# A change to a kernel

A Trainium2 kernel in raw Bass. Each change is traced through the code before it is run; then its result is given, and at the end why.

## The inputs

From the reference program:

~~~python
D_MODEL = 1024
BATCH = 1
SEQ = 256
DEPTH = 1
DEC_BATCH = 8
DEC_SEQ = 8
PAST_LEN = 2048
PAGE_SIZE = 128
D_CONV = D_MODEL // 2
CONV_WIDTH = 3
D_POOL = D_MODEL // 2
POOL_WINDOWS = (2, 4, 8, 16)
N_POOL_GROUPS = len(POOL_WINDOWS)
POOL_GROUP = D_POOL // N_POOL_GROUPS
POOL_HIST = max(POOL_WINDOWS) - 1
D_IN_PROJ = 3 * D_CONV + D_POOL + 2 * D_MODEL
SPLITS = [D_CONV, 2 * D_CONV, 3 * D_CONV, 3 * D_CONV + D_POOL, 3 * D_CONV + D_POOL + D_MODEL]
N_EXPERTS = 32
TOP_K = 4
D_EXPERT = D_MODEL
SWIGLU_LIMIT = 7.0
SWIGLU_ALPHA = 1.702
MOE_BLOCK = 128
LN_EPS = 1e-5
DEEPNORM_ALPHA = (2 * DEPTH) ** 0.25
DEEPNORM_BETA = (8 * DEPTH) ** -0.25
kernel_name = "hybrid_conv_pool_moe_decode_step"
_drawn_inputs = setup_inputs
def setup_inputs(seed: int = 0) -> dict:
    key = jax.random.key(seed)
    ks = jax.random.split(key, 26)
    def nrm(k, shape, scale):
        return jax.random.normal(k, shape, jnp.float32) * scale
    L, D, E, F = DEPTH, D_MODEL, N_EXPERTS, D_EXPERT
    return {
        "x_prompt": nrm(ks[0], (BATCH, SEQ, D), 1.0),
        "x_sample": nrm(ks[1], (DEC_BATCH, DEC_SEQ, D), 1.0),
        "c_prompt": nrm(ks[2], (BATCH, D), 1.0),
        "c_sample": nrm(ks[3], (DEC_BATCH, D), 1.0),
        "state_conv": nrm(ks[4], (L, DEC_BATCH, CONV_WIDTH - 1, D_CONV), 1.0),
        "state_pool": nrm(ks[5], (L, DEC_BATCH, POOL_HIST, D_POOL), 1.0),
        "w_ada": nrm(ks[6], (L, D, 6 * D), 0.5 * D ** -0.5),
        "b_ada": nrm(ks[7], (L, 6 * D), 0.02),
        "w_in": nrm(ks[8], (L, D, D_IN_PROJ), D ** -0.5),
        "conv_w": nrm(ks[9], (L, CONV_WIDTH, D_CONV), CONV_WIDTH ** -0.5),
        "w_out_a": nrm(ks[10], (L, D_CONV, D), D_CONV ** -0.5),
        "w_pool": nrm(ks[11], (L, N_POOL_GROUPS, POOL_GROUP, POOL_GROUP), POOL_GROUP ** -0.5),
        "ls_pool": 1.0 + nrm(ks[12], (L, D_POOL), 0.02),
        "w_out_b": nrm(ks[13], (L, D_POOL, D), D_POOL ** -0.5),
        "w_o": nrm(ks[14], (L, D, D), DEEPNORM_BETA * D ** -0.5),
        "ln1_g": 1.0 + nrm(ks[15], (L, D), 0.02),
        "ln1_b": nrm(ks[16], (L, D), 0.02),
        "w_router": nrm(ks[17], (L, D, E), D ** -0.5),
        "b_router": nrm(ks[18], (L, E), 0.01),
        "w_up": nrm(ks[19], (L, E, D, 2 * F), D ** -0.5),
        "b_up": nrm(ks[20], (L, E, 2 * F), 0.02),
        "w_down": nrm(ks[21], (L, E, F, D), DEEPNORM_BETA * F ** -0.5),
        "b_down": nrm(ks[22], (L, E, D), 0.02),
        "ln2_g": 1.0 + nrm(ks[23], (L, D), 0.02),
        "ln2_b": nrm(ks[24], (L, D), 0.02),
    }
def setup_inputs(seed=0):
    import zlib
    import numpy as np
    out = dict(_drawn_inputs(seed))
    spreads = {}
    factors = {'ls_pool': 33.834,
     'b_router': 26.016,
     'b_up': 26.596,
     'b_down': 42.538,
     'ln2_g': 24.454,
     'ln2_b': 23.958,
     'ln1_g': 2.679,
     'state_conv': 4.571,
     'ln1_b': 5.989}
    for name, (base, spread) in spreads.items():
        noise = np.random.default_rng([zlib.crc32(name.encode()), seed]).standard_normal(out[name].shape)
        drawn = base * np.exp(spread * noise) if base else spread * noise
        out[name] = __import__('jax').numpy.asarray(drawn.astype(out[name].dtype))
    for name, factor in factors.items():
        out[name] = (out[name] * factor).astype(out[name].dtype)
    return out
~~~

## The kernel

This version passes the check below. Parts that the changes do not touch are left out, as marked.

~~~python
from contextlib import ExitStack
import numpy as np
import concourse.bass as bass
from concourse import mybir
F32 = mybir.dt.float32
BF16 = mybir.dt.bfloat16
I32 = mybir.dt.int32
U32 = mybir.dt.uint32
ALU = mybir.AluOpType
ACT = mybir.ActivationFunctionType
AX_X = mybir.AxisListType.X
P = 128
D = 1024
DC = 512
KC = D // P
NP_TOK = 256
NSEQ, TSEQ = 8, 8
NS_TOK = NSEQ * TSEQ
NT = NP_TOK + NS_TOK
ROWS = (P, P, NS_TOK)
NC_ROWS = 1 + NSEQ
HIST_C, HIST_P = 2, 15
WINDOWS = (2, 4, 8, 16)
E = 32
TOPK = 4
SLOTS = 64
MAXR = -(-NT // SLOTS)
# ... lines 28 to 30 left out
ALPHA = 2.0 ** 0.25
C_ID, C_TRI, C_ONE, C_TRI1, C_IOTA, C_INV = 0, 128, 256, 384, 416, 736
C_SEL = C_INV + 4 * HIST_P
C_N = C_SEL + E
RING = 6
CH = 4096
EXPERT_CHUNKS = 6
FRONT_CHUNKS = 24
FRONT = (
    ["c_T", "chan_T"] + ["ada0", "mod_T"] + [f"x_T{k}" for k in range(KC)] + ["conv_hist_T", "pool_hist_T"]
    + [f"proj{m}" for m in (4, 5, 6, 7, 8, 9, 10, 11, 0, 1, 2, 3, 12, 13, 14, 15)]
    + [f"proj{m}" for m in range(16, 32)]
# ... lines 43 to 50 stand in the diff
PER_ROUND = [1, 1, 1, 1, 2, 1, 3, 2]
def front_place(name):
    n = FRONT.index(name)
    return n % 8, n // 8
def front_uses(bank):
    return len([n for n in range(len(FRONT)) if n % 8 == bank])
def program(nc, a, o):
    ctx = ExitStack()
    with ctx:
        def sb(name, shape, dt=F32):
            return ctx.enter_context(nc.sbuf_tensor(name, shape, dt))
        def sem(name):
            return ctx.enter_context(nc.semaphore(name))
        ring = sb("ring", [P, RING, CH])
        front = sb("front", [P, 18720])
        hx = sb("hx", [P, 3, D])
        tail_rows = sb("tail_rows", [P, 4 * D])
        const = sb("const", [P, C_N])
        small = sb("small", [P, 700])
        table = sb("table", [1, 192], I32)
        top_index = sb("top_index", [P, 3, 8], U32)
        mod_rows = nc.dram_tensor("mod_rows", [NC_ROWS, 6 * D], F32)
        bank = [ctx.enter_context(nc.psum_tensor(f"bank{b}", [P, 512], F32)) for b in range(8)]
        def region(t, at, *shape):
            n = int(np.prod(shape))
            v = t[:, at:at + n]
            if len(shape) == 2:
                return v.rearrange("p (a b) -> p a b", a=shape[0])
            if len(shape) == 3:
                return v.rearrange("p (a b c) -> p a b c", a=shape[0], b=shape[1])
            return v
        ident = const[:, C_ID:C_ID + P]
# ... lines 83 to 97 left out
        yg_T = region(front, 10852, 4, NT)
        ga_T = region(front, 12132, KC, NT)
        gb_T = region(front, 14692, KC, NT)
        sum_p = region(front, 17252, 2, HIST_P + NP_TOK)
        sum_s = region(front, 17800, 2, NSEQ, HIST_P + TSEQ)
        keep_s = region(front, 18168, 4, NSEQ, HIST_C)
        keep_ps = region(front, 18232, 4, NSEQ, HIST_P)
        c_rows = region(front, 12132, D)
        chan_rows = region(front, 13156, P)
        conv_hist = region(front, 10852, DC)
        pool_hist = region(front, 11364, DC)
        mod = region(tail_rows, 0, 3, 512)
        b_ada_rows = region(tail_rows, 1536, 3, 512)
        sg_c = region(small, 0, KC, NC_ROWS)
        sc_T = region(small, 72, KC, NC_ROWS)
        chan = region(small, 144, 16)
# ... lines 114 to 119 stand in the diff
        S_gate = region(front, 6664, 3, P)
        x_rows = region(front, 7048, 512)
        up_sel = region(front, 7560, SLOTS // 2).bitcast(BF16)
        glu = region(front, 8292, 2, 256)
        lin = region(front, 8804, 2, 256)
        sig = region(front, 9316, 2, 256)
        act_rows = region(front, 9828, 512)
        act_T = region(front, 10340, 4, P)
        x_T = region(front, 10852, 4, P)
        P_gate = region(front, 11364, NT)
# ... lines 130 to 135 stand in the diff
        mod_T = region(front, 17252 - 0, 4, P)
        stats = region(front, 17252, 12)
        aggr = region(front, 17264, 2)
# ... lines 139 to 144 stand in the diff
        mask = region(front, 17416, 3, E)
        eq = region(front, 17512, 3, E)
        gate = region(front, 17608, 3, E)
        gsum = region(front, 17704, 3)
        rank = region(front, 17707, 3, E)
# ... lines 150 to 154 left out
        bank_full = [sem(f"bank_full{b}") for b in range(8)]
        bank_free = [sem(f"bank_free{b}") for b in range(8)]
        chunk_landed = [sem(f"chunk_landed{s}") for s in range(RING)]
        chunk_used = [sem(f"chunk_used{s}") for s in range(RING)]
        const_landed = sem("const_landed")
        rows_landed = sem("rows_landed")
        x_landed = sem("x_landed")
        hist_landed = sem("hist_landed")
        bada_landed = sem("bada_landed")
# ... lines 164 to 169 left out
        out_stored = sem("out_stored")
# ... lines 171 to 173 left out
        diff_ready = sem("diff_ready")
        conv_ready = sem("conv_ready")
        v_ready = sem("v_ready")
        keep_ready = sem("keep_ready")
# ... lines 178 to 183 stand in the diff
        passed_ready = sem("passed_ready")
        table_ready = sem("table_ready")
        parts_step = sem("parts_step")
        b_up_ready = sem("b_up_ready")
# ... lines 188 to 201 left out
        y_ready = sem("y_ready")
        block = ctx.enter_context(nc.Block())
        def front_slot(n):
            return n % RING
        def expert_slot(c):
            return (c + 2) % RING
        def landed_before(s):
            return len([n for n in range(FRONT_CHUNKS) if n % RING == s])
        def last_result(n):
            if n in (3, 15, 19):
# ... lines 212 to 218 stand in the diff
            if last_result(n) is None:
                s = n % RING
                eng.wait_ge(chunk_used[s], len([m for m in range(n + 1) if m % RING == s and last_result(m) is None]))
            else:
# ... lines 223 to 225 left out
        IN_CHUNK, OUTA_CHUNK, OUTB_CHUNK, O_CHUNK = 4, 20, 21, 22
        def wait_full(eng, name):
            b, n = front_place(name)
            eng.wait_ge(bank_full[b], n + 1)
            return bank[b]
        def wait_read(eng, name):
            b, n = front_place(name)
            eng.wait_ge(bank_free[b], n + 1)
        @block.sync
        def _(sp):
            w_ada = a["w_ada"][0].rearrange("(k p) n -> p k n", p=P)
            w_in = a["w_in"][0].rearrange("(k p) n -> p k n", p=P)
            def front_chunk(n, src, shape):
                s = front_slot(n)
                if n >= RING:
# ... lines 241 to 251 stand in the diff
                                w_ada[:, 2 * i:2 * i + 2, third * 2048:(third + 1) * 2048], (2, 2048))
            front_chunk(OUTA_CHUNK, a["w_out_a"][0].rearrange("(k p) n -> p k n", p=P), (4, D))
            front_chunk(OUTB_CHUNK, a["w_out_b"][0].rearrange("(k p) n -> p k n", p=P), (4, D))
            for i in range(2):
                front_chunk(O_CHUNK + i, a["w_o"][0, i * 512:(i + 1) * 512, :].rearrange("(k p) n -> p k n", p=P),
                            (4, D))
            wait_chunk_read(sp, 18)
            wait_chunk_read(sp, 19)
            sp.wait_ge(mod_stored, 16 * 12)
            sp.dma_start(ring[:, 0, 0:3 * D], mod_rows[0, 2 * D:5 * D].partition_broadcast(P)).then_inc(norm1_landed, 16)
            sp.dma_start(ring[:, 0, 3 * D:], a["ln1_g"][0].partition_broadcast(P)).then_inc(norm1_landed, 16)
            for s in range(NSEQ):
                sp.dma_start(ring[TSEQ * s:TSEQ * (s + 1), 1, 0:3 * D],
                             mod_rows[1 + s, 2 * D:5 * D].partition_broadcast(TSEQ)).then_inc(norm1_landed, 16)
            sp.dma_start(ring[:, 1, 3 * D:], a["ln1_b"][0].partition_broadcast(P)).then_inc(norm1_landed, 16)
            def expert_chunk(c, e):
                s = expert_slot(c)
                if c < 4:
                    j, half = divmod(c, 2)
                    for g in range(2):
                        src = a["w_up"][0][:, half * 512:(half + 1) * 512, g * D + j * 512:g * D + (j + 1) * 512]
                        sp.dma_start(ring[:, s, g * 2048:(g + 1) * 2048].rearrange("p (k m) -> p k m", k=4),
                                     src.rearrange("e (k p) m -> p e k m", p=P)[:, e]).then_inc(chunk_landed[s], 16)
                else:
                    src = a["w_down"][0][:, (c - 4) * 512:(c - 3) * 512, :].rearrange("e (k p) m -> p e k m", p=P)
                    sp.dma_start(ring[:, s, :].rearrange("p (k m) -> p k m", k=4), src[:, e]).then_inc(chunk_landed[s], 16)
            for c in range(EXPERT_CHUNKS):
                if expert_slot(c) < 2:
                    sp.wait_ge(v_ready, 3)
                else:
                    wait_chunk_read(sp, 18 + expert_slot(c))
                expert_chunk(c, 0)
            sp.wait_ge(table_ready, 1)
            ends_with = {1: B_UP[0], 3: B_UP[1], 5: B_DOWN}
            with sp.Fori(1, E) as e:
                rounds_done = sp.value_load(table[0:1, bass.ds(e + 127, 1)], min_val=1, max_val=52)
                for c in range(EXPERT_CHUNKS):
                    if c in ends_with:
                        b = ends_with[c]
                        sp.wait_ge(bank_full[b], rounds_done + front_uses(b))
                    else:
                        s = expert_slot(c)
                        sp.wait_ge(chunk_used[s], rounds_done + used_before(s))
# ... lines 295 to 312 stand in the diff
            rows = ((o["conv_p"][0, 0], 2, 0), (o["conv_s"][0].rearrange("s t d -> (s t) d"), 16, 1),
                    (o["pool_p"][0, 0], 15, 2), (o["pool_s"][0].rearrange("s t d -> (s t) d"), 120, 3))
            for dst, n, i in rows:
                pool.dma_start(dst, state_rows[0:n, i, :]).then_inc(out_stored, 16)
            for n in range(3):
                wait_read(pool, f"ada{n}")
                for q in range(4):
                    pool.dma_start(mod_rows[:, n * 2048 + q * 512:n * 2048 + (q + 1) * 512],
                                   mod[32 * q:32 * q + NC_ROWS, n, :]).then_inc(mod_stored, 16)
            wait_full(pool, "pool3")
            pool.dma_start(w_router, a["w_router"][0].rearrange("(k p) e -> p k e", p=P)).then_inc(router_landed, 16)
            pool.dma_start(b_router, a["b_router"][0].partition_broadcast(P)).then_inc(router_landed, 16)
            pool.wait_ge(mod_stored, 16 * 12)
            pool.dma_start(tail_rows[:, 0:D], mod_rows[0, 5 * D:].partition_broadcast(P)).then_inc(tail_landed, 16)
            for s in range(NSEQ):
                pool.dma_start(tail_rows[TSEQ * s:TSEQ * (s + 1), D:2 * D],
                               mod_rows[1 + s, 5 * D:].partition_broadcast(TSEQ)).then_inc(tail_landed, 16)
            pool.dma_start(tail_rows[:, 2 * D:3 * D], a["ln2_g"][0].partition_broadcast(P)).then_inc(tail_landed, 16)
            pool.dma_start(tail_rows[:, 3 * D:], a["ln2_b"][0].partition_broadcast(P)).then_inc(tail_landed, 16)
            wait_full(pool, "state_ps")
            pool.wait_ge(conv_ready, 4)
            for q in range(3):
                pool.dma_start(b_up_rows[32 * q:32 * q + E, :], a["b_up"][0]).then_inc(bias_landed, 16)
            done = [0]
            def part(ins):
                done[0] += 1
                ins.then_inc(parts_step, 1)
                pool.wait_ge(parts_step, done[0])
            part(pool.memset(b_up_parts, 0.0))
            pool.wait_ge(bias_landed, 48)
            for q in range(3):
                rows, parts = b_up_rows[32 * q:32 * q + E, :], b_up_parts[32 * q:32 * q + E, :]
                for i in range(q):
                    part(pool.tensor_copy(parts, rows))
                    part(pool.tensor_tensor(rows, rows, parts, ALU.subtract))
                part(pool.tensor_copy(parts, rows))
# ... lines 349 to 358 stand in the diff
            mm = nc.tensor.matmul
            def take(name):
                b, n = front_place(name)
                if n:
                    pe.wait_ge(bank_free[b], n)
                return bank[b]
            def done(name, ins):
                ins.then_inc(bank_full[front_place(name)[0]], 1)
            def chunk(n):
                s = front_slot(n)
                pe.wait_ge(chunk_landed[s], 16 * (n // RING + 1))
                return ring[:, s, :]
            pe.wait_ge(const_landed, 16)
            pe.wait_ge(rows_landed, 64)
            ps = take("c_T")
            for k in range(KC):
# ... lines 375 to 379 left out
            def ada(third):
                ps = take(f"ada{third}")
                for i in range(4):
# ... lines 383 to 388 left out
                    if i < 3:
                        last.then_inc(chunk_used[front_slot(ADA_CHUNK[third] + i)], 1)
# ... lines 391 to 398 left out
            pe.wait_ge(x_landed, 32)
# ... lines 400 to 405 left out
            pe.wait_ge(hist_landed, 32)
# ... lines 407 to 433 left out
            for name, r, piece in pieces:
# ... lines 435 to 437 left out
                done(name, last)
# ... lines 439 to 442 left out
            for m in range(8):
                ps = take(f"out_a{m}")
                for k in range(4):
                    last = mm(ps[:, 0:NT], w[:, k, m * P:(m + 1) * P], y_in_T[:, k, :], start=k == 0, stop=k == 3)
                done(f"out_a{m}", last)
            for g in range(4):
                wait_read(pe, f"pool{g}")
            w = chunk(OUTB_CHUNK).rearrange("p (k m) -> p k m", k=4)
            for m in range(8):
                ps = take(f"out_b{m}")
                for k in range(4):
# ... lines 454 to 487 stand in the diff
                for i in range(t + 1):
                    lhs = tri if i == t else ones
                    last = mm(ps[0:ROWS[t], t * E:(t + 1) * E], lhs[0:ROWS[i], 0:ROWS[t]], mask[0:ROWS[i], i, :],
                              start=i == 0, stop=i == t)
            done("rank", last)
            ps = take("counts")
            for t in range(3):
                last = mm(ps[0:E, 0:1], mask[0:ROWS[t], t, :], ones[0:ROWS[t], 0:1], start=t == 0, stop=t == 2)
            done("counts", last)
            pe.wait_ge(rounds_ready, 1)
            ps = take("bounds")
            done("bounds", mm(ps[0:E, 0:1], tri_incl[0:E, :], rounds[0:E, :], start=True, stop=True))
            pe.wait_ge(passed_ready, 1)
            ps = take("table")
            mm(ps[0:1, 0:NROUND], ones[0:E, 0:1], passed[0:E, :], start=True, stop=True)
            mm(ps[0:1, NROUND:2 * NROUND], rounds[0:E, :], passed[0:E, :], start=True, stop=True)
# ... lines 504 to 510 left out
            def gather(n, x_rows_read=None):
# ... lines 512 to 518 left out
                last.then_inc(bank_full[B_X], 1)
            def x_transposes(n, xT_read=None):
# ... lines 521 to 525 left out
                last.then_inc(bank_full[B_XT], 1)
            def combine(n, pieces):
                for i in pieces:
# ... lines 529 to 532 left out
                    pe.wait_ge(bank_free[b], front_uses(b) + PER_ROUND[b] * n + COMBINE_BANKS[:i].count(b))
# ... lines 534 to 540 left out
                    last.then_inc(bank_full[b], 1)
            pe.wait_ge(table_ready, 1)
            G = pe.value_load(table[0:1, 159:160], min_val=1, max_val=52)
            gather(0)
            x_transposes(0)
            pe.wait_ge(b_up_ready, 1)
            with pe.Fori(0, G) as g:
                e = pe.value_load(table[0:1, bass.ds(g, 1)], min_val=0, max_val=E - 1)
                for j in range(2):
                    b = B_UP[j]
                    pe.wait_ge(bank_free[b], g + front_uses(b))
                    if j == 0:
                        pe.wait_ge(sel_ready, g + 1)
                    for h in range(2):
                        at = j * 512 + h * 256
# ... lines 556 to 559 left out
                    for k in range(KC):
# ... lines 561 to 567 left out
                        if k == 3:
                            last.then_inc(chunk_used[s], 1)
                    last.then_inc(bank_full[b], 1)
# ... lines 571 to 576 left out
                last.then_inc(bank_full[B_T], 1)
# ... lines 578 to 584 left out
                last.then_inc(bank_full[B_T], 1)
                for k in range(KC):
# ... lines 587 to 593 left out
                    if k == 3:
                        last.then_inc(chunk_used[s], 1)
                last.then_inc(bank_full[B_DOWN], 1)
            combine(G, range(5))
        @block.scalar
        def _(act):
            AF = nc.scalar.activation
            def free(name, ins):
                ins.then_inc(bank_free[front_place(name)[0]], 1)
            ps = wait_full(act, "c_T")
            AF(sg_c, ps[:, 0:KC * NC_ROWS].rearrange("p (k b) -> p k b", k=KC), ACT.Sigmoid).then_inc(c_sig_ready, 1)
            for m in (4, 5, 6, 7):
                ps = wait_full(act, f"proj{m}")
                free(f"proj{m}", AF(c_T[:, m - 4, :], ps[:, 0:NT], ACT.Copy))
            for m in range(4):
                ps = wait_full(act, f"proj{m}")
                free(f"proj{m}", AF(b_T[:, m, :], ps[:, 0:NT], ACT.Copy))
            for m in range(16, 32):
                ps = wait_full(act, f"proj{m}")
                dst = ga_T if m < 24 else gb_T
                free(f"proj{m}", AF(dst[:, (m - 16) % 8, :], ps[:, 0:NT], ACT.Sigmoid))
# ... lines 615 to 629 stand in the diff
                act.wait_ge(bank_full[B_X], front_uses(B_X) + n + 1)
                AF(x_rows[:, :], bank[B_X][:, :], ACT.Copy).then_inc(x_rows_ready, 1)
            def xT_copy(n):
                act.wait_ge(bank_full[B_XT], front_uses(B_XT) + n + 1)
                AF(x_T[:, :, :], bank[B_XT][:, :].rearrange("p (q s) -> p q s", q=4), ACT.Copy).then_inc(xT_ready, 1)
            act.wait_ge(table_ready, 1)
            G = act.value_load(table[0:1, 159:160], min_val=1, max_val=52)
            x_copy(0)
            xT_copy(0)
            with act.Fori(0, G) as g:
                for j in range(2):
                    act.wait_ge(glu_ready, 2 * g + j + 1)
                    AF(sig[:, j, :], glu[:, j, :], ACT.Sigmoid, scale=SWISH).then_inc(sig_ready, 1)
                x_copy(g + 1)
                act.wait_ge(bank_full[B_T], front_uses(B_T) + 2 * g + 1)
                AF(act_T[:, :, :], bank[B_T][:, :].rearrange("p (q s) -> p q s", q=4), ACT.Copy).then_inc(actT_ready, 1)
                xT_copy(g + 1)
                act.wait_ge(bank_full[B_T], front_uses(B_T) + 2 * g + 2)
                AF(P_gate[0:SLOTS, :], bank[B_T][0:SLOTS, 0:NT], ACT.Copy).then_inc(Pg_ready, 1)
# ... lines 649 to 656 stand in the diff
            steps = [0]
            origin = [0]
            step_sem = [dve_step]
            def step(ins):
                steps[0] += 1
                ins.then_inc(step_sem[0], 1)
                dve.wait_ge(step_sem[0], origin[0] + steps[0])
            def signal(ins, sem, value):
                ins.then_inc(sem, 1)
                dve.wait_ge(sem, value)
            def free(name, ins):
                b, n = front_place(name)
                signal(ins, bank_free[b], n + 1)
            TS, TT, STT = v.tensor_scalar, v.tensor_tensor, v.scalar_tensor_tensor
# ... lines 671 to 678 left out
            dve.wait_ge(bada_landed, 64)
            def ada(third):
                ps = wait_full(dve, f"ada{third}")
                for q in range(4):
                    r = slice(32 * q, 32 * q + NC_ROWS)
                    ins = TT(mod[r, third, :], ps[r, :], b_ada_rows[r, third, :], ALU.add)
# ... lines 685 to 731 left out
            for b in range(4):
# ... lines 733 to 737 left out
                for j in (1, 2):
                    step(STT(yp, z_p[:, b, j:j + NP_TOK], tap(j), yp, ALU.mult, ALU.add))
                    step(STT(ys, z_s[:, b, :, j:j + TSEQ], tap(j), ys, ALU.mult, ALU.add))
                signal(TT(y_in_T[:, b, :], y_in_T[:, b, :], b_T[:, b, :], ALU.mult), conv_ready, b + 1)
            for g in range(4):
                ps = wait_full(dve, f"pool{g}")
                free(f"pool{g}", TS(yg_T[:, g, :], ps[:, 0:NT], chan[:, 12 + g:13 + g], None, ALU.mult))
            ada(1)
            ada(2)
            for m in range(KC):
                ps = wait_full(dve, f"out_a{m}")
                wait_read(dve, f"proj{16 + m}")
                free(f"out_a{m}", TT(ga_T[:, m, :], ga_T[:, m, :], ps[:, 0:NT], ALU.mult))
            for m in range(KC):
                ps = wait_full(dve, f"out_b{m}")
                wait_read(dve, f"proj{24 + m}")
                step(TT(gb_T[:, m, :], gb_T[:, m, :], ps[:, 0:NT], ALU.mult))
# ... lines 755 to 761 stand in the diff
                step(v.bn_aggr(aggr[0:r, :], stats[0:r, :]))
                normed[0] += 1
# ... lines 764 to 801 stand in the diff
            by_e = lambda t: t.to_broadcast([P, 3, E])
            experts = iota[:, 0:E].unsqueeze(1).to_broadcast([P, 3, E])
            signal(TT(eq, L, by_e(top[:, :, 0:1]), ALU.subtract), logit_ready, 1)
            step(TT(mask, experts, by_e(top_f[:, :, 0:1]), ALU.is_equal))
            dve.wait_ge(exp_ready, 1)
            for k in range(1, TOPK):
                step(TT(eq, experts, by_e(top_f[:, :, k:k + 1]), ALU.is_equal))
                ins = TT(mask, mask, eq, ALU.add)
                step(ins) if k < TOPK - 1 else signal(ins, mask_ready, 1)
            step(TT(gate, gate, mask, ALU.mult))
            step(v.reduce_sum(gsum, gate, AX_X))
            step(v.reciprocal(gsum, gsum))
            signal(TT(gate, gate, by_e(gsum.unsqueeze(2)), ALU.mult), softmax_ready, 1)
            ps = wait_full(dve, "rank")
            step(v.memset(rank, -1.0))
            for t in range(3):
                r = ROWS[t]
                ins = STT(rank[0:r, t, :], ps[0:r, t * E:(t + 1) * E], 1.0, mask[0:r, t, :], ALU.add, ALU.mult)
# ... lines 820 to 822 left out
            ps = wait_full(dve, "counts")
            free("counts", v.tensor_copy(count[0:E, :], ps[0:E, 0:1]))
            step(TS(rounds[0:E, :], count[0:E, :], float(SLOTS), 1.0, ALU.is_gt, ALU.add))
            for i in range(2, MAXR):
                ins = STT(rounds[0:E, :], count[0:E, :], float(i * SLOTS), rounds[0:E, :], ALU.is_gt, ALU.add)
                step(ins) if i < MAXR - 1 else signal(ins, rounds_ready, 1)
            ps = wait_full(dve, "bounds")
            free("bounds", v.tensor_copy(bound[0:E, :], ps[0:E, 0:1]))
            signal(TS(passed[0:E, :], iota[0:E, 0:NROUND], bound[0:E, :], None, ALU.is_ge), passed_ready, 1)
            ps = wait_full(dve, "table")
# ... lines 833 to 835 left out
            free("table", v.tensor_copy(table[0:1, 2 * NROUND:2 * NROUND + E], ps[0:1, 2 * NROUND:2 * NROUND + E]))
# ... lines 837 to 839 left out
            ps = wait_full(dve, "gate_T")
            free("gate_T", v.tensor_copy(P_gate[0:E, :], ps[0:E, 0:NT]))
# ... lines 842 to 845 left out
            G = dve.value_load(table[0:1, 159:160], min_val=1, max_val=52)
# ... lines 847 to 854 left out
            def add_up(n):
                used = {6: 0, 7: 0}
                for i, b in enumerate(COMBINE_BANKS):
                    used[b] += 1
                    value = front_uses(b) + PER_ROUND[b] * n + used[b]
                    dve.wait_ge(bank_full[b], value)
                    signal(TT(Y[:, i, :], Y[:, i, :], bank[b][:, :], ALU.add), bank_free[b], value)
# ... lines 862 to 867 left out
            with dve.Fori(0, G) as g:
                steps[0] = 0
                origin[0] = g * PER_LOOP + before
                e = dve.value_load(table[0:1, bass.ds(g + 1, 1)], min_val=0, max_val=E - 1)
                base = dve.value_load(table[0:1, bass.ds(g + NROUND + 1, 1)], min_val=0, max_val=(MAXR - 1) * SLOTS)
                dve.wait_ge(bank_full[B_X], g + front_uses(B_X) + 1)
                one_hots(g + 1, e, base)
                for j in range(2):
                    b = B_UP[j]
                    dve.wait_ge(bank_full[b], g + front_uses(b) + 1)
                    signal(TS(glu[:, j, :], bank[b][:, 0:256], LIMIT, None, ALU.min), glu_ready, 2 * g + j + 1)
                    signal(TS(lin[:, j, :], bank[b][:, 256:512], -LIMIT, LIMIT, ALU.max, ALU.min), bank_free[b],
                           g + front_uses(b) + 1)
                    step(STT(lin[:, j, :], lin[:, j, :], 1.0, glu[:, j, :], ALU.add, ALU.mult))
                    dve.wait_ge(sig_ready, 2 * g + j + 1)
                    signal(TT(act_rows[:, j * 256:(j + 1) * 256], lin[:, j, :], sig[:, j, :], ALU.mult), act_ready, 2 * g + j + 1)
                select_bias(g + 1, e)
                add_up(g)
# ... lines 886 to 904 stand in the diff
OUTPUTS = {"y_p": (1, NP_TOK, D), "y_s": (NSEQ, TSEQ, D), "conv_p": (1, 1, HIST_C, DC), "pool_p": (1, 1, HIST_P, DC),
           "conv_s": (1, NSEQ, HIST_C, DC), "pool_s": (1, NSEQ, HIST_P, DC)}
def constants():
    c = np.zeros((P, C_N), np.float32)
# ... lines 909 to 911 left out
    c[:, C_TRI1:C_TRI1 + E] = np.triu(np.ones((P, E)))
    c[:, C_IOTA:C_IOTA + NT] = np.arange(NT)
    for g, w in enumerate(WINDOWS):
        c[:, C_INV + g * HIST_P:C_INV + (g + 1) * HIST_P] = 1.0 / np.minimum(w, np.arange(HIST_P) + 1)
    for q in range(3):
        c[32 * q:32 * q + E, C_SEL:C_SEL + E] = np.eye(E)
# ... lines 918 to 929 left out
~~~

## The check

Each version is built for the chip and then run in the instruction-level simulator with its race detector on. The run must end, and the outputs must be finite and agree with the reference within bounds. A version can fail by a data race, a semaphore race, a deadlock, NaN or inf, wrong values, a read of memory that it has not written, or a refusal by the build. The simulator fills memory that was never written with NaN and refuses most reads of bytes that still belong to an earlier tile. The race detector takes semaphore waits and drains, with what follows from them, as order. Queue order serves between TensorE's matmuls and transposes, except in the row-tile case below; on another engine it does not order a compute instruction's write after an earlier compute instruction's read, whatever the distance. It also counts as data races, when nothing orders them, two engines on one PSUM bank and 32-partition quadrant, reads included; two matmuls from different row tiles of one tiling mode into one bank and quadrant; and two Pool instructions in which different Q7 cores both read or both write the same 16 partitions, the cores being counted from each operand's start partition. A wait on an engine's compute instruction covers its earlier compute instructions. Most reads of SBUF or PSUM bytes last written under another tensor's name are refused, padding included.

## Change 1, to the kernel above

~~~diff
--- before.py
+++ after.py
@@ -43,8 +43,8 @@
     + [f"pool{g}" for g in range(4)]
     + ["state_cp", "state_cs", "state_pp", "state_ps"] + ["ada1", "ada2"]
     + [f"out_a{m}" for m in range(8)] + [f"out_b{m}" for m in range(8)]
-    + [f"o{t}{h}" for t in range(3) for h in range(2)]
-    + [f"v_T{k}" for k in range(KC)] + ["logits", "rank", "counts", "bounds", "table", "gate_T"]
+    + ["o00", "o01", "o10", "o11", "v_T00", "v_T01", "o2", "logits0", "v_T10", "v_T11", "logits1", "v_T20", "v_T21",
+       "logits2", "rank", "counts", "bounds", "table", "gate_T"]
 )
 B_UP, B_X, B_DOWN, B_T, B_XT, B_C = (0, 1), 2, 3, 4, 5, (6, 7)
 COMBINE_BANKS = (6, 7, 6, 7, 6)
@@ -114,6 +114,7 @@
         state_rows = region(front, 0, 4, DC)
         V = region(front, 0, 3, D)
         b_up_rows = region(front, 3072, 2 * D)
+        norm1_rows = region(front, 3072, 2, D)
         b_up_parts = region(front, 5120, D).bitcast(BF16)
         v_T = region(front, 8292, KC, NT)
         S = region(front, 6472, 3, SLOTS)
@@ -130,6 +131,7 @@
         O_rows = region(front, 11684, 2, 512)
         Y = region(front, 14692, 5, 512)
         y2_rows = region(front, 12708, 512)
+        Y_2 = region(front, 13220, 512)
         w_pool = region(small, 160, 4, P)
         w_router = region(small, 160, KC, E)
         b_router = region(small, 672 - 256, E)
@@ -139,6 +141,7 @@
         rstd = region(front, 17266, 1)
         ln_rows = region(front, 10852, D)
         rstd2 = region(front, 17267, 1)
+        shift = region(front, 17268, 1)
         L = region(front, 17272, 3, E)
         top = region(front, 17368, 3, 8)
         top_f = region(front, 17392, 3, 8)
@@ -178,6 +181,12 @@
         logit_ready = sem("logit_ready")
         var_ready = sem("var_ready")
         sqrt_ready = sem("sqrt_ready")
+        rstd_ready = sem("rstd_ready")
+        row_normed = sem("row_normed")
+        o2_moved = sem("o2_moved")
+        norm1_again = sem("norm1_again")
+        h_step = sem("h_step")
+        h_ready = sem("h_ready")
         exp_ready = sem("exp_ready")
         mask_ready = sem("mask_ready")
         rounds_ready = sem("rounds_ready")
@@ -212,7 +221,7 @@
                 return f"ada{(3, 15, 19).index(n)}"
             if 4 <= n < 12:
                 return f"proj{4 * IN_ORDER[n - 4] + 3}"
-            return {20: "out_a7", 21: "out_b7", 23: "o21"}.get(n)
+            return {20: "out_a7", 21: "out_b7", 23: "o2"}.get(n)
         def used_before(s):
             return len([n for n in range(FRONT_CHUNKS) if n % RING == s and last_result(n) is None])
         def wait_chunk_read(eng, n):
@@ -241,11 +250,26 @@
                     wait_chunk_read(sp, n - RING)
                 dst = ring[:, s, :].rearrange("p (a b) -> p a b", a=shape[0])
                 sp.dma_start(dst, src).then_inc(chunk_landed[s], 16)
+            sp.dma_start(const[:, :], a["const"]).then_inc(const_landed, 16)
+            sp.dma_start(c_rows[0:1, :], a["c_prompt"]).then_inc(rows_landed, 16)
+            sp.dma_start(c_rows[1:NC_ROWS, :], a["c_sample"]).then_inc(rows_landed, 16)
+            sp.dma_start(chan_rows[0:12, :], a["conv_w"][0].rearrange("j (b i) -> (j b) i", i=P)).then_inc(rows_landed, 16)
+            sp.dma_start(chan_rows[12:16, :], a["ls_pool"][0].rearrange("(b i) -> b i", i=P)).then_inc(rows_landed, 16)
             for i in range(4):
                 front_chunk(ADA_CHUNK[0] + i, w_ada[:, 2 * i:2 * i + 2, 0:2048], (2, 2048))
+                if i == 0:
+                    for q in range(4):
+                        src = a["b_ada"][0].rearrange("(n q m) -> n q m", n=3, q=4)[:, q, :]
+                        sp.dma_start(b_ada_rows[32 * q:32 * q + NC_ROWS, :, :], src.partition_broadcast(NC_ROWS)).then_inc(bada_landed, 16)
+                if i == 1:
+                    sp.dma_start(hx[:, 0:2, :], a["x_prompt"][0].rearrange("(t p) d -> p t d", p=P)).then_inc(x_landed, 16)
+                    sp.dma_start(hx[0:NS_TOK, 2, :], a["x_sample"].rearrange("s t d -> (s t) d")).then_inc(x_landed, 16)
             for i in range(8):
                 m = IN_ORDER[i]
                 front_chunk(IN_CHUNK + i, w_in[:, :, m * 512:(m + 1) * 512], (8, 512))
+                if i == 1:
+                    sp.dma_start(conv_hist[0:NSEQ * HIST_C, :], a["state_conv"][0].rearrange("s t d -> (s t) d")).then_inc(hist_landed, 16)
+                    sp.dma_start(pool_hist[0:NSEQ * HIST_P, :], a["state_pool"][0].rearrange("s t d -> (s t) d")).then_inc(hist_landed, 16)
             for third in (1, 2):
                 for i in range(4):
                     front_chunk(ADA_CHUNK[third] + i,
@@ -295,18 +319,6 @@
                     expert_chunk(c, e)
         @block.gpsimd
         def _(pool):
-            pool.dma_start(const[:, :], a["const"]).then_inc(const_landed, 16)
-            pool.dma_start(c_rows[0:1, :], a["c_prompt"]).then_inc(rows_landed, 16)
-            pool.dma_start(c_rows[1:NC_ROWS, :], a["c_sample"]).then_inc(rows_landed, 16)
-            pool.dma_start(chan_rows[0:12, :], a["conv_w"][0].rearrange("j (b i) -> (j b) i", i=P)).then_inc(rows_landed, 16)
-            pool.dma_start(chan_rows[12:16, :], a["ls_pool"][0].rearrange("(b i) -> b i", i=P)).then_inc(rows_landed, 16)
-            for q in range(4):
-                src = a["b_ada"][0].rearrange("(n q m) -> n q m", n=3, q=4)[:, q, :]
-                pool.dma_start(b_ada_rows[32 * q:32 * q + NC_ROWS, :, :], src.partition_broadcast(NC_ROWS)).then_inc(bada_landed, 16)
-            pool.dma_start(hx[:, 0:2, :], a["x_prompt"][0].rearrange("(t p) d -> p t d", p=P)).then_inc(x_landed, 16)
-            pool.dma_start(hx[0:NS_TOK, 2, :], a["x_sample"].rearrange("s t d -> (s t) d")).then_inc(x_landed, 16)
-            pool.dma_start(conv_hist[0:NSEQ * HIST_C, :], a["state_conv"][0].rearrange("s t d -> (s t) d")).then_inc(hist_landed, 16)
-            pool.dma_start(pool_hist[0:NSEQ * HIST_P, :], a["state_pool"][0].rearrange("s t d -> (s t) d")).then_inc(hist_landed, 16)
             pool.dma_start(w_pool, a["w_pool"][0].rearrange("g c d -> c g d")).then_inc(pool_w_landed, 16)
             for name in ("state_cp", "state_cs", "state_pp", "state_ps"):
                 wait_read(pool, name)
@@ -349,10 +361,30 @@
             pool.memset(b_up_rows[0:1, 0:1], 0.0).then_inc(b_up_ready, 1)
             pool.wait_ge(O_cleared, 1)
             pool.dma_start(O_rows[0:E, :, :], a["b_down"][0].rearrange("e (h m) -> e h m", h=2)).then_inc(b_down_landed, 16)
+            pool.wait_ge(b_up_ready, 1)
+            pool.dma_start(norm1_rows[:, 0, :], a["ln1_g"][0].partition_broadcast(P)).then_inc(norm1_again, 16)
+            pool.dma_start(norm1_rows[:, 1, :], a["ln1_b"][0].partition_broadcast(P)).then_inc(norm1_again, 16)
+            pool.wait_ge(norm1_again, 32)
+            for t in range(3):
+                r = ROWS[t]
+                row = hx[0:r, t, :]
+                pool.wait_ge(v_ready, t + 1)
+                pool.tensor_tensor(row, row, norm1_rows[0:r, 0, :], ALU.mult).then_inc(h_step, 1)
+                pool.wait_ge(h_step, 2 * t + 1)
+                pool.tensor_tensor(row, row, norm1_rows[0:r, 1, :], ALU.add).then_inc(h_step, 1)
+                pool.wait_ge(h_step, 2 * t + 2)
+                pool.tensor_scalar(row, row, ALPHA, 1.0, ALU.mult, ALU.mult).then_inc(h_ready, 1)
             outs = (o["y_p"][0, 0:P], o["y_p"][0, P:2 * P], o["y_s"].rearrange("s t d -> (s t) d"))
-            for t in range(3):
-                pool.wait_ge(y_ready, t + 1)
-                pool.dma_start(outs[t], V[0:ROWS[t], t, :]).then_inc(out_stored, 16)
+            for t in range(2):
+                row = V[:, t, :]
+                pool.wait_ge(row_normed, 4 + t)
+                pool.tensor_tensor(row, row, tail_rows[:, 2 * D:3 * D], ALU.mult).then_inc(h_step, 1)
+                pool.wait_ge(h_step, 7 + 2 * t)
+                pool.tensor_tensor(row, row, tail_rows[:, 3 * D:], ALU.add).then_inc(h_step, 1)
+                pool.wait_ge(h_step, 8 + 2 * t)
+                pool.dma_start(outs[t], row).then_inc(out_stored, 16)
+            pool.wait_ge(y_ready, 1)
+            pool.dma_start(outs[2], V[0:NS_TOK, 2, :]).then_inc(out_stored, 16)
             pool.wait_ge(out_stored, 16 * 7)
         @block.tensor
         def _(pe):
@@ -454,34 +486,46 @@
                     last = mm(ps[:, 0:NT], w[:, k, m * P:(m + 1) * P], yg_T[:, k, :], start=k == 0, stop=k == 3)
                 done(f"out_b{m}", last)
             wo = [chunk(O_CHUNK + i).rearrange("p (k m) -> p k m", k=4) for i in range(2)]
-            for t in range(3):
-                r = ROWS[t]
+            for t in range(2):
                 for h in range(2):
                     ps = take(f"o{t}{h}")
                     for k in range(KC):
                         if t == 0 and h == 0:
                             wait_read(pe, f"out_b{k}")
-                        last = mm(ps[0:r, :], ga_T[:, k, t * P:t * P + r], wo[k // 4][:, k % 4, h * 512:(h + 1) * 512],
+                        last = mm(ps[:, :], ga_T[:, k, t * P:(t + 1) * P], wo[k // 4][:, k % 4, h * 512:(h + 1) * 512],
                                   start=k == 0, stop=k == KC - 1)
-                        if k == 3 and t == 2 and h == 1:
-                            last.then_inc(chunk_used[front_slot(O_CHUNK)], 1)
                     done(f"o{t}{h}", last)
-            pe.wait_ge(v_ready, 3)
+            def v_transposes(t):
+                pe.wait_ge(v_ready, t + 1)
+                r = ROWS[t]
+                for half in range(2):
+                    ps = take(f"v_T{t}{half}")
+                    for i in range(4):
+                        k = 4 * half + i
+                        last = nc.tensor.transpose(ps[:, i * P:i * P + r], V[0:r, t, k * P:(k + 1) * P], ident[0:r, 0:r])
+                    done(f"v_T{t}{half}", last)
+            def logits(t):
+                ps = take(f"logits{t}")
+                for k in range(KC):
+                    if k % 4 == 0:
+                        wait_read(pe, f"v_T{t}{k // 4}")
+                    last = mm(ps[0:ROWS[t], 0:E], v_T[:, k, t * P:t * P + ROWS[t]], w_router[:, k, :],
+                              start=k == 0, stop=k == KC - 1)
+                done(f"logits{t}", last)
+            v_transposes(0)
+            ps = take("o2")
             for k in range(KC):
-                ps = take(f"v_T{k}")
-                for t in range(3):
-                    r = ROWS[t]
-                    last = nc.tensor.transpose(ps[:, t * P:t * P + r], V[0:r, t, k * P:(k + 1) * P], ident[0:r, 0:r])
-                done(f"v_T{k}", last)
+                for h in range(2):
+                    last = mm(ps[64 * h:64 * h + 64, :], ga_T[:, k, 2 * P:NT], wo[k // 4][:, k % 4, h * 512:(h + 1) * 512],
+                              start=k == 0, stop=k == KC - 1)
+                if k == 3:
+                    last.then_inc(chunk_used[front_slot(O_CHUNK)], 1)
+            done("o2", last)
             pe.wait_ge(router_landed, 32)
-            for k in range(KC):
-                wait_read(pe, f"v_T{k}")
-            ps = take("logits")
-            for t in range(3):
-                for k in range(KC):
-                    last = mm(ps[0:ROWS[t], t * E:(t + 1) * E], v_T[:, k, t * P:t * P + ROWS[t]], w_router[:, k, :],
-                              start=k == 0, stop=k == KC - 1)
-            done("logits", last)
+            logits(0)
+            for t in (1, 2):
+                v_transposes(t)
+                logits(t)
             pe.wait_ge(mask_ready, 1)
             ps = take("rank")
             for t in range(3):
@@ -615,15 +659,28 @@
             for i, (name, r) in enumerate((("state_cp", 2), ("state_cs", 16), ("state_pp", 15), ("state_ps", 120))):
                 ps = wait_full(act, name)
                 free(name, AF(state_rows[0:r, i, :], ps[0:r, :], ACT.Copy))
-            def root(n):
+            def root(n, row):
                 r = ROWS[n % 3]
+                if n:
+                    act.wait_ge(row_normed, n)
                 act.wait_ge(var_ready, n + 1)
                 AF(rstd[0:r, :], aggr[0:r, 1:2], ACT.Sqrt).then_inc(sqrt_ready, 1)
-            for n in range(3):
-                root(n)
-            for k in range(KC):
-                ps = wait_full(act, f"v_T{k}")
-                free(f"v_T{k}", AF(v_T[:, k, :], ps[:, 0:NT], ACT.Copy))
+                act.wait_ge(rstd_ready, n + 1)
+                AF(row, row, ACT.Identity, bias=shift[0:r, :], scale=rstd[0:r, :]).then_inc(row_normed, 1)
+            def vT_copy(t):
+                r = ROWS[t]
+                for half in range(2):
+                    ps = wait_full(act, f"v_T{t}{half}")[:, :].rearrange("p (k t) -> p k t", k=4)
+                    free(f"v_T{t}{half}", AF(v_T[:, 4 * half:4 * half + 4, t * P:t * P + r], ps[:, :, 0:r], ACT.Copy))
+            root(0, hx[:, 0, :])
+            root(1, hx[:, 1, :])
+            vT_copy(0)
+            ps = wait_full(act, "o2")
+            act.wait_ge(row_normed, 2)
+            AF(ln_rows[0:NS_TOK, 512:], ps[64:P, :], ACT.Copy).then_inc(o2_moved, 1)
+            root(2, hx[0:NS_TOK, 2, :])
+            vT_copy(1)
+            vT_copy(2)
             act.wait_ge(logit_ready, 1)
             AF(gate[:, :, :], eq[:, :, :], ACT.Exp).then_inc(exp_ready, 1)
             def x_copy(n):
@@ -649,8 +706,11 @@
                 act.wait_ge(bank_full[B_DOWN], g + front_uses(B_DOWN) + 1)
                 for h in range(2):
                     AF(O_rows[0:SLOTS, h, :], bank[B_DOWN][64 * h:64 * h + 64, :], ACT.Copy).then_inc(O_ready, 1)
-            for n in range(3, 6):
-                root(n)
+            root(3, V[:, 0, :])
+            act.wait_ge(bank_full[COMBINE_BANKS[4]], front_uses(6) + 3 * (G + 1))
+            AF(y2_rows[0:NS_TOK, :], bank[6][64:P, :], ACT.Copy).then_inc(o2_moved, 1)
+            root(4, V[:, 1, :])
+            root(5, V[0:NS_TOK, 2, :])
         @block.vector
         def _(dve):
             v = nc.vector
@@ -755,7 +815,7 @@
                 free(f"out_b{m}", TT(ga_T[:, m, :], ga_T[:, m, :], gb_T[:, m, :], ALU.add))
             step(v.memset(Y, 0.0))
             normed = [0]
-            def normalise(dst, row, gain, offset, last):
+            def normalise(row):
                 r = row.shape[0]
                 step(v.bn_stats(stats[0:r, 0:6], row[:, 0:512]))
                 step(v.bn_stats(stats[0:r, 6:12], row[:, 512:]))
@@ -764,38 +824,45 @@
                 signal(TS(aggr[0:r, 1:2], aggr[0:r, 1:2], EPS, None, ALU.add), var_ready, normed[0])
                 dve.wait_ge(sqrt_ready, normed[0])
                 step(v.reciprocal(rstd[0:r, :], rstd[0:r, :]))
-                step(TT(rstd2[0:r, :], rstd[0:r, :], rstd[0:r, :], ALU.mult))
-                step(TT(rstd2[0:r, :], rstd2[0:r, :], aggr[0:r, 1:2], ALU.mult))
+                step(STT(rstd2[0:r, :], rstd[0:r, :], rstd[0:r, :], aggr[0:r, 1:2], ALU.mult, ALU.mult))
                 step(TS(rstd2[0:r, :], rstd2[0:r, :], -0.5, 1.5, ALU.mult, ALU.add))
                 step(TT(rstd[0:r, :], rstd[0:r, :], rstd2[0:r, :], ALU.mult))
-                step(TS(row, row, aggr[0:r, 0:1], rstd[0:r, :], ALU.subtract, ALU.mult))
-                step(TT(row, row, gain, ALU.mult))
-                last(TT(dst, row, offset, ALU.add))
+                signal(STT(shift[0:r, :], aggr[0:r, 0:1], -1.0, rstd[0:r, :], ALU.mult, ALU.mult), rstd_ready, normed[0])
             dve.wait_ge(norm1_landed, 16 * (3 + NSEQ))
+            for i, r in ((0, P), (1, NS_TOK)):
+                vec = ring[0:r, i, 0:3 * D].rearrange("p (i d) -> p i d", i=3)
+                tmp = ln_rows[0:r, :]
+                step(STT(tmp, vec[:, 2, :], 1.0, ring[0:r, 1, 3 * D:], ALU.add, ALU.mult))
+                step(TT(vec[:, 1, :], vec[:, 1, :], tmp, ALU.add))
+                step(STT(vec[:, 2, :], vec[:, 2, :], 1.0, ring[0:r, 0, 3 * D:], ALU.add, ALU.mult))
             dve.wait_ge(out_stored, 64)
             for t in range(3):
                 r = ROWS[t]
                 vec = ring[0:r, 0 if t < 2 else 1, 0:3 * D].rearrange("p (i d) -> p i d", i=3)
                 row = ln_rows[0:r, :]
-                for h in range(2):
-                    ps = wait_full(dve, f"o{t}{h}")
-                    free(f"o{t}{h}", TT(row[:, h * 512:(h + 1) * 512], ps[0:r, :], vec[:, 0, h * 512:(h + 1) * 512], ALU.mult))
-                step(STT(row, hx[0:r, t, :], ALPHA, row, ALU.mult, ALU.add))
-                normalise(hx[0:r, t, :], row, ring[0:r, 0, 3 * D:], ring[0:r, 1, 3 * D:], step)
-                step(STT(V[0:r, t, :], vec[:, 2, :], 1.0, hx[0:r, t, :], ALU.add, ALU.mult))
+                if t < 2:
+                    for h in range(2):
+                        ps = wait_full(dve, f"o{t}{h}")
+                        free(f"o{t}{h}", TT(row[:, h * 512:(h + 1) * 512], ps[0:r, :], vec[:, 0, h * 512:(h + 1) * 512], ALU.mult))
+                else:
+                    dve.wait_ge(o2_moved, 1)
+                    ps = wait_full(dve, "o2")
+                    free("o2", TT(row[:, 0:512], ps[0:r, :], vec[:, 0, 0:512], ALU.mult))
+                    step(TT(row[:, 512:], row[:, 512:], vec[:, 0, 512:], ALU.mult))
+                step(STT(hx[0:r, t, :], hx[0:r, t, :], ALPHA, row, ALU.mult, ALU.add))
+                normalise(hx[0:r, t, :])
+                dve.wait_ge(row_normed, t + 1)
+                step(TT(V[0:r, t, :], hx[0:r, t, :], vec[:, 2, :], ALU.mult))
                 signal(TT(V[0:r, t, :], V[0:r, t, :], vec[:, 1, :], ALU.add), v_ready, t + 1)
             signal(v.memset(O_rows, 0.0), O_cleared, 1)
             dve.wait_ge(router_landed, 32)
             step(v.memset(L, 0.0))
             step(v.memset(top, 0.0))
             step(v.memset(top_f, 0.0))
-            ps = wait_full(dve, "logits")
             for t in range(3):
                 r = ROWS[t]
-                ins = TT(L[0:r, t, :], ps[0:r, t * E:(t + 1) * E], b_router[0:r, :], ALU.add)
-                step(ins) if t < 2 else free("logits", ins)
-            for t in range(3):
-                r = ROWS[t]
+                ps = wait_full(dve, f"logits{t}")
+                free(f"logits{t}", TT(L[0:r, t, :], ps[0:r, 0:E], b_router[0:r, :], ALU.add))
                 step(v.max(top[0:r, t, :], L[0:r, t, :]))
                 step(v.max_index(top_index[0:r, t, :], top[0:r, t, :], L[0:r, t, :]))
                 step(v.tensor_copy(top_f[0:r, t, :], top_index[0:r, t, :]))
@@ -886,19 +953,42 @@
                 dve.wait_ge(bank_full[B_T], g * 2 + front_uses(B_T) + 2)
                 gated(g + 1, e)
                 assert steps[0] == PER_LOOP
-            add_up(G)
             steps[0], origin[0], step_sem[0] = 0, 0, tail_step
             dve.wait_ge(tail_landed, 16 * (3 + NSEQ))
-            step(v.tensor_copy(y2_rows[0:NS_TOK, :], Y[64:P, 4, :]))
+            dve.wait_ge(h_ready, 3)
+            dve.wait_ge(bank_full[B_X], G + front_uses(B_X) + 1)
+            step(v.tensor_copy(Y_2[0:NS_TOK, :], Y[64:P, 4, :]))
+            gate2 = lambda t, h: tail_rows[0:ROWS[t], (0 if t < 2 else D) + h * 512:(0 if t < 2 else D) + (h + 1) * 512]
             for t in range(3):
                 r = ROWS[t]
-                row = V[0:r, t, :]
                 for h in range(2):
-                    f = Y[0:r, 2 * t + h, :] if t < 2 else (Y[0:r, 4, :], y2_rows[0:r, :])[h]
-                    at = (0 if t < 2 else D) + h * 512
-                    step(TT(row[:, h * 512:(h + 1) * 512], f, tail_rows[0:r, at:at + 512], ALU.mult))
-                step(STT(row, hx[0:r, t, :], ALPHA, row, ALU.mult, ALU.add))
-                normalise(row, row, tail_rows[0:r, 2 * D:3 * D], tail_rows[0:r, 3 * D:], lambda ins, t=t: signal(ins, y_ready, t + 1))
+                    f = Y[0:r, 2 * t + h, :] if t < 2 else (Y[0:r, 4, :], Y_2[0:r, :])[h]
+                    step(TT(V[0:r, t, h * 512:(h + 1) * 512], f, gate2(t, h), ALU.mult))
+                step(TT(V[0:r, t, :], V[0:r, t, :], hx[0:r, t, :], ALU.add))
+            used = {6: 0, 7: 0}
+            for t in range(3):
+                r = ROWS[t]
+                for h in range(2):
+                    i = 2 * t + h
+                    if i < 5:
+                        b = COMBINE_BANKS[i]
+                        used[b] += 1
+                        value = G * PER_ROUND[b] + (front_uses(b) + used[b])
+                        dve.wait_ge(bank_full[b], value)
+                        if i == 4:
+                            dve.wait_ge(o2_moved, 2)
+                        signal(TT(Y[0:r, i, :], bank[b][0:r, :], gate2(t, h), ALU.mult), bank_free[b], value)
+                        share = Y[0:r, i, :]
+                    else:
+                        step(TT(y2_rows[0:r, :], y2_rows[0:r, :], gate2(t, h), ALU.mult))
+                        share = y2_rows[0:r, :]
+                    half = V[0:r, t, h * 512:(h + 1) * 512]
+                    step(TT(half, half, share, ALU.add))
+                normalise(V[0:r, t, :])
+            r = ROWS[2]
+            dve.wait_ge(row_normed, 6)
+            step(TT(V[0:r, 2, :], V[0:r, 2, :], tail_rows[0:r, 2 * D:3 * D], ALU.mult))
+            signal(TT(V[0:r, 2, :], V[0:r, 2, :], tail_rows[0:r, 3 * D:], ALU.add), y_ready, 1)
 INPUTS = ["x_prompt", "x_sample", "c_prompt", "c_sample", "state_conv", "state_pool", "w_ada", "b_ada", "w_in",
           "conv_w", "w_out_a", "w_pool", "ls_pool", "w_out_b", "w_o", "ln1_g", "ln1_b", "w_router", "b_router",
           "w_up", "b_up", "w_down", "b_down", "ln2_g", "ln2_b"]
~~~

### Trace

1. Hunks in order.
 - FRONT: `o2`, `v_T{t}{half}` and `logits{t}` replace six o, eight v_T and one logits entry, so bank numbers shift.
 - Regions: `norm1_rows` at 3072, `Y_2` at 13220, `shift` at 17268.
 - Six semaphores added; chunk 23's last reader becomes `o2`.
 - SP takes over the early loads from Pool.
 - Pool: after `b_down`, reloads ln1 vectors, finishes `hx`, and applies the ln2 affine for two rows.
 - PE: o for t<2, per-tile transposes, packed o2, per-tile logits.
 - ACT: `root` applies the normalisation; `vT_copy`; two moves of partitions 64-127.
 - DVE: folded norm1 vectors, `normalise(row)`, per-tile logits, and a tail that replaces `add_up(G)`.

2. FRONT by number: out_b 64-71, o00 72 (bank 0), o01 73, o10 74, o11 75 (bank 3), v_T00 76 (4), v_T01 77 (5), o2 78 (6), logits0 79 (7), v_T10 80 (0), v_T11 81 (1), logits1 82 (2), v_T20 83 (3), v_T21 84 (4), logits2 85 (5), rank 86 (6), counts 87 (7), bounds 88 (0), table 89 (1), gate_T 90 (2). PE's take order is the same list. `front_uses` gives 12 for banks 0-2 and 11 for the rest, and the printed loop counts use that function.

3. Does a cycle form in the front? PE does o00 to o11, then waits `v_ready` 1. DVE t=0 needs o00 and o01, ACT root(0), `row_normed` 1. DVE t=1 gives `v_ready` 2. DVE t=2 waits `o2_moved` 1; ACT gives it after root(1), vT_copy(0) and o2 full, and PE runs o2 after v_transposes(0). root(2) follows on ACT. v_T10 takes bank 0 at `bank_free` 10, which o00's free supplies; v_T21 takes bank 4 after ACT frees v_T00; rank takes bank 6 after o2's free. No edge returns.

4. Is o2 legal in one bank? h=0 writes partitions 0-63, h=1 writes 64-127, interleaved over k with `start=k == 0`. The Trainium skill's PSUM page says `first_mm` clears bits only in the quadrants written, so the groups are independent. Both use K=128, so the row tile is the same. ACT reads 64:P; DVE reads 0:64 only after `o2_moved`, and frees the bank, so rank is ordered behind both readers.

5. ACT's o2 copy writes `ln_rows[0:64, 512:]`. Could DVE still be reading t=1's row? ACT has waited `rstd_ready` 2 in root(1), which DVE signals after its stepped `STT(hx...)`. Ordered.

6. Chunk accounting: chunk 22's `chunk_used[4]` increment is at k=3 of o2, after all t<2 reads; it still fires once. Chunk 23 hangs on `o2`, the last reader.

7. `root` and `normalise` share aggr, rstd, shift. Could ACT's next Sqrt overwrite rstd while Identity reads it? `act.wait_ge(row_normed, n)` closes that. DVE's next shift write follows `sqrt_ready` n+2, which ACT gives after that wait, so Identity's read is over. bn_aggr overwrites aggr only after the earlier `sqrt_ready`. In the front, DVE waits `row_normed` t+1 before reading hx.

8. Arithmetic: shift is -mean*rstd, and Identity gives x*rstd+shift. rstd2 is rstd*rstd*(var+eps), the same Newton step. `vec[1]` becomes shift + b(1+s), computed before `vec[2]` becomes g(1+s); slots 0 and 1 hold ln1_g and ln1_b at 3*D. V equals the old value. Pool makes hx = ALPHA*(xhat*g+b), the residual that the tail adds.

9. `v_T` (8292-10852) is now written after `v_ready` 1 rather than 3. DVE has waited all out_b by then, so the earlier PE reads are complete. ACT writes columns of tile t while PE reads another tile's columns; the bytes are disjoint, and logits(t) waits both halves' `wait_read`. For t=2 only 0:64 of each transposed block is read, which is what was written.

10. `norm1_rows` overlays `b_up_rows`. Every printed split waits `parts_step`, and Pool waits `b_up_ready` after the final memset, so the DMA follows. Pool waits `norm1_again` 32 before use and `v_ready` t+1 before touching hx, hence after DVE's last read. h_step: 1 to 6, then 7, 8, 9, 10. All waits meet those counts. All operands are SBUF, starting at partition 0.

11. Moved loads: const, rows, bada, x and hist are issued by SP before its first wait (chunk 6), the hist pair after chunk 5. Counts: rows 64, bada 64, x 32, hist 32, as awaited. hx is overwritten by DVE only after PE's early transposes are covered by the o waits.

12. Loop banks: gate_T now sits in bank 2, which is B_X. Could gather(0) write before DVE reads gate_T? The waits in gather are left out. The printed neighbours read `bank_free` with `front_uses`, and the gather's one-hots come from DVE after gate_T's copy. No printed line shows a conflict.

13. Tail, deadlock: DVE waits `h_ready` 3 (Pool needs only v_ready and O_cleared) and bank_full[2] at G+13, which G+1 gathers reach. PE's combine(G): i=2 needs i=0's free, i=3 needs i=1's, i=4 needs i=2's. DVE frees 0 and 1, then normalises t=0 with root(3). At t=1 it frees 2 and 3, so piece 4 completes and ACT's wait 11+3(G+1) is met; ACT copies, then root(4) serves DVE. At i=4 DVE waits `o2_moved` 2. No cycle.

14. Tail, bytes: `y2_rows` 12708-13220 and `Y_2` 13220-13732 lie clear of O_rows (ends 12708) and Y (starts 14692). `Y_2` takes the old upper half before Y[0:64,4] is overwritten. V is rewritten only after the last gather. V = gate*Y + hx + gate*last share; nothing is counted twice. ACT reads bank 6's upper half before DVE reads its lower.

15. Pool's `row_normed` 4+t matches root(3), root(4). `tail_landed` reaches Pool through DVE, rstd_ready and row_normed. DVE does not touch V rows 0 and 1 afterwards. Row 2 waits `row_normed` 6, then `y_ready` 1. out_stored totals 7*16.

16. Nothing found fails. The riskiest access is ACT's upper-half read of bank 6 against DVE and PE; `act.wait_ge(bank_full[COMBINE_BANKS[4]], ...)` and `dve.wait_ge(o2_moved, 2)` close it. Remaining doubt lies in left-out lines. The forecast is a pass.

Verdict before the run: it passes the check (chance of passing: 84 in 100).

### Result

The version passed the check.

## Why change 1 passed

A near version failed with a data race:

~~~text
RaceCondition: Single-core race (core 0)
WRITE(front) without proper synchronization with prior op WRITE(front) which is Pool instruction #49, but this WRITE is only synchronized with Pool instructions through #48. The current op is SDMA packets on SWDGE queue 0 (qPoolDynamic) engines 0,1,2,3,4,5,6,7,8,9,10,11,12,13,14,15 (#34 on engine 0).
Prior Instruction I-291 :  PL Memset wait:S[parts_step]>=10 out=[dt.float32@front_set+3072:[[18720, 1], [1, 1]]] mode=Const constant=0  update:S[b_up_ready]++1
[cut]
~~~

From that version to this one:

~~~diff
--- before.py
+++ after.py
@@ -362,4 +362,5 @@
             pool.wait_ge(O_cleared, 1)
             pool.dma_start(O_rows[0:E, :, :], a["b_down"][0].rearrange("e (h m) -> e h m", h=2)).then_inc(b_down_landed, 16)
+            pool.wait_ge(b_up_ready, 1)
             pool.dma_start(norm1_rows[:, 0, :], a["ln1_g"][0].partition_broadcast(P)).then_inc(norm1_again, 16)
             pool.dma_start(norm1_rows[:, 1, :], a["ln1_b"][0].partition_broadcast(P)).then_inc(norm1_again, 16)
@@ -661,4 +662,6 @@
             def root(n, row):
                 r = ROWS[n % 3]
+                if n:
+                    act.wait_ge(row_normed, n)
                 act.wait_ge(var_ready, n + 1)
                 AF(rstd[0:r, :], aggr[0:r, 1:2], ACT.Sqrt).then_inc(sqrt_ready, 1)
@@ -704,8 +707,9 @@
                 for h in range(2):
                     AF(O_rows[0:SLOTS, h, :], bank[B_DOWN][64 * h:64 * h + 64, :], ACT.Copy).then_inc(O_ready, 1)
+            root(3, V[:, 0, :])
             act.wait_ge(bank_full[COMBINE_BANKS[4]], front_uses(6) + 3 * (G + 1))
             AF(y2_rows[0:NS_TOK, :], bank[6][64:P, :], ACT.Copy).then_inc(o2_moved, 1)
-            for t in range(3):
-                root(3 + t, V[0:ROWS[t], t, :])
+            root(4, V[:, 1, :])
+            root(5, V[0:NS_TOK, 2, :])
         @block.vector
         def _(dve):
~~~

The place that could most easily have broken is the reuse of columns 3072 onward of `front`. `norm1_rows` lies over `b_up_rows`, and the last write there is `pool.memset(b_up_rows[0:1, 0:1], 0.0).then_inc(b_up_ready, 1)`. That memset increments only `b_up_ready`, and the `O_cleared` wait that follows it is a DVE signal, and DVE never waits for `b_up_ready`, so it says nothing about the memset's completion. The added `pool.wait_ge(b_up_ready, 1)` orders the `ln1_g` DMA behind it.

The near version lacked that line. Its message names the pair: the Pool Memset I-291, which updates `b_up_ready`, and an SDMA write on qPoolDynamic that was synchronized only through Pool instruction #48, not #49. The destination slice of the DMA is not in the message, but the missing wait stands directly before the `norm1_rows[:, 0, :]` load. The deciding rule comes from the message: issue on the same Pool queue does not order a DMA's write after an earlier Pool compute write; a completion wait does.

The other two differences, `act.wait_ge(row_normed, n)` in `root` and moving `root(3, V[:, 0, :])` before the wait on bank 6, matter only in the tail, which that run did not reach: `root(0)` to `root(2)` had run before `O_cleared` let Pool go on to that DMA, and there DVE's own waits on `row_normed` order them. What each difference prevents was not run separately.

On a chip. No chip run of this version is shown, and a pass in the simulator leaves that open.

The trace in hindsight. The forecast was right. Step 10 decided it: it saw that `norm1_rows` overlays `b_up_rows` and closed the overlap with Pool's wait on `b_up_ready` after the final memset, the line the near version lacked. Step 7 rested the rstd reuse on `act.wait_ge(row_normed, n)` and step 13 relied on root(3) preceding the bank 6 wait; both are lines that the near version also lacked. Step 1 slips, without effect: `o00` to `o11` stay in FRONT, so just two of the six o entries are replaced, as step 2 lists correctly. Step 12 rested partly on left-out lines, the gather waits; the pass settles these for the simulator.

To carry over. When a DMA is made to reuse a region that the issuing engine's own compute instruction last wrote, check for a wait on that instruction's semaphore or an explicit drain before the DMA; a wait on another engine's signal in between does not cover it unless that signal is itself ordered after the instruction.
